# A change to a kernel

A Trainium2 kernel in raw Bass. Each change is traced through the code before it is run; then its result is given, and at the end why.

## The inputs

From the reference program:

~~~python
D_MODEL = 2048
BATCH = 1
SEQ = 256
DEPTH = 1
CHUNK = 64
MIX_WIDTH = D_MODEL
RET_HEADS = 4
RET_DIM = MIX_WIDTH // 2 // RET_HEADS
RET_WIDTH = RET_HEADS * RET_DIM
ATT_Q_HEADS = 16
ATT_KV_HEADS = 2
ATT_GROUP = ATT_Q_HEADS // ATT_KV_HEADS
ATT_DIM = (MIX_WIDTH - RET_WIDTH) // ATT_Q_HEADS
ATT_WIDTH = ATT_Q_HEADS * ATT_DIM
ATT_KV_WIDTH = ATT_KV_HEADS * ATT_DIM
WINDOW = 128
WINDOW_CHUNKS = WINDOW // CHUNK
D_FF = 5632
CONV_WIDTH = 3
RET_ROT_BASE = 10000.0
EPS = 1e-6
IN_WIDTH = 4 * RET_WIDTH + ATT_WIDTH + 2 * ATT_KV_WIDTH
N_MOD = 6
kernel_name = "hybrid_retention_swa_convglu_adaln"
_drawn_inputs = setup_inputs
def setup_inputs(seed: int = 0) -> dict:
    key = jax.random.key(seed)
    ks = jax.random.split(key, 20)
    f32 = jnp.float32
    n = lambda k, shape, s: jax.random.normal(k, shape, f32) * s
    return {
        "x": n(ks[0], (BATCH, SEQ, D_MODEL), 1.0),
        "c": n(ks[1], (BATCH, D_MODEL), 1.0),
        "w_ada": n(ks[2], (DEPTH, D_MODEL, N_MOD * D_MODEL), 0.5 * D_MODEL ** -0.5),
        "b_ada": n(ks[3], (DEPTH, N_MOD * D_MODEL), 0.02),
        "g_mix": 1.0 + n(ks[4], (DEPTH, D_MODEL), 0.05),
        "w_in": n(ks[5], (DEPTH, D_MODEL, IN_WIDTH), D_MODEL ** -0.5),
        "b_in": n(ks[6], (DEPTH, IN_WIDTH), 0.02),
        "sinks": n(ks[7], (DEPTH, ATT_Q_HEADS), 1.0),
        "w_out": n(ks[8], (DEPTH, MIX_WIDTH, D_MODEL), MIX_WIDTH ** -0.5),
        "g_ffn": 1.0 + n(ks[9], (DEPTH, D_MODEL), 0.05),
        "w_up": n(ks[10], (DEPTH, D_MODEL, 2 * D_FF), D_MODEL ** -0.5),
        "w_conv": n(ks[11], (DEPTH, CONV_WIDTH, D_FF), CONV_WIDTH ** -0.5),
        "b_conv": n(ks[12], (DEPTH, D_FF), 0.02),
        "w_down": n(ks[13], (DEPTH, D_FF, D_MODEL), D_FF ** -0.5),
        "w_final_ada": n(ks[14], (D_MODEL, 2 * D_MODEL), 0.5 * D_MODEL ** -0.5),
        "b_final_ada": n(ks[15], (2 * D_MODEL,), 0.02),
        "g_final": 1.0 + n(ks[16], (D_MODEL,), 0.05),
    }
def setup_inputs(seed=0):
    import zlib
    import numpy as np
    out = dict(_drawn_inputs(seed))
    spreads = {}
    factors = {'g_mix': 4.289, 'b_in': 6.597, 'sinks': 8.0, 'g_ffn': 3.695, 'b_conv': 8.0}
    for name, (base, spread) in spreads.items():
        noise = np.random.default_rng([zlib.crc32(name.encode()), seed]).standard_normal(out[name].shape)
        drawn = base * np.exp(spread * noise) if base else spread * noise
        out[name] = __import__('jax').numpy.asarray(drawn.astype(out[name].dtype))
    for name, factor in factors.items():
        out[name] = (out[name] * factor).astype(out[name].dtype)
    return out
~~~

## The kernel

This version passes the check below. Parts that the changes do not touch are left out, as marked.

~~~python
from contextlib import ExitStack
import numpy as np
import concourse.bass as bass
from concourse import mybir
F32 = mybir.dt.float32
F32R = mybir.dt.float32r
ALU = mybir.AluOpType
ACT = mybir.ActivationFunctionType
P = 128
D, S, FF = 2048, 256, 5632
CHUNK = 64
KT = D // P
TT = S // P
RH, RD = 4, 256
AH, AKV, AD = 16, 2, 64
FT = FF // P
EPS = 1e-6
GW = 1024
RING = 4
# ... lines 20 to 26 left out
STEP_RQB = 4 * FRONT
STEP_RK, STEP_RV, STEP_RG, STEP_WO0, STEP_WO1, STEP_UP = (STEP_RQB + KT // 2 + KT * i for i in range(6))
HEAD_BANK = (5, 6, 7, 4)
UG = FF // (GW // 2)
STEP_DN = STEP_UP + UG * KT
STEPS = STEP_DN + 2 * FT
LOOP = 8
# ... lines 34 to 39 stand in the diff
    with ctx:
        def sb(name, shape, dt=F32):
            return ctx.enter_context(nc.sbuf_tensor(name, shape, dt))
        def sem(name):
            return ctx.enter_context(nc.semaphore(name))
# ... lines 45 to 54 left out
        ident = sb("ident", [P, P])
        ones = sb("ones", [P, P])
        c_act = sb("c_act", [P, KT])
        c_pad = sb("c_pad", [P, KT, 32])
# ... lines 59 to 67 left out
        smx = sb("smx", [P, 6, 16])
        aqT = arena[:, 0:2048].rearrange("p (i s) -> p i s", s=S)
        k2 = arena[:, 2048:2560].rearrange("p (i s) -> p i s", s=S)
        av = arena[:, 2560:2816].rearrange("p (t d) -> p t d", d=P)
        cs = arena[:, 2816:3328].rearrange("p (i s) -> p i s", s=S)
        p0 = arena[:, 3328:4352].rearrange("p (h k) -> p h k", k=P)
        p1 = arena[:, 4352:6400].rearrange("p (h k) -> p h k", k=S)
# ... lines 75 to 83 left out
        avT = arena[:, 11520:11520 + S]
# ... lines 85 to 94 left out
        ps = ctx.enter_context(nc.psum_tensor("ps", [P, 8, 512], F32))
# ... lines 96 to 105 left out
        ada_in = [sem(f"ada_in{i}") for i in range(2 * RING)]
        bias_in = sem("bias_in")
        hi_ready = sem("hi_ready")
        lo_ready = sem("lo_ready")
        step_done = sem("step_done")
# ... lines 111 to 116 stand in the diff
        cact_ready = sem("cact_ready")
        ones_ready = sem("ones_ready")
# ... lines 119 to 128 left out
        aq_ready = sem("aq_ready")
        k2_ready = sem("k2_ready")
        vt_ps = sem("vt_ps")
        av_ready = sem("av_ready")
# ... lines 133 to 135 left out
        sc_ps = sem("sc_ps")
        sc_done = sem("sc_done")
        nm_ready = sem("nm_ready")
        exp_done = sem("exp_done")
        esink = sem("esink")
        p_norm = sem("p_norm")
        pt_ps = sem("pt_ps")
        pt_done = sem("pt_done")
        pt_used = sem("pt_used")
        att_ready = sem("att_ready")
# ... lines 146 to 180 left out
            return raw[:, raw_slot(step), step % 2 * GW:(step % 2 + 1) * GW]
        def raw_value(step):
# ... lines 183 to 198 stand in the diff
            return job % 4 if job < JOB_GT2 else (job - JOB_GT2) % 4
# ... lines 200 to 205 stand in the diff
        def _(sp):
            def load(chunk, src, k=2):
# ... lines 208 to 214 left out
            sp.dma_start(ident[:, :], eye[:, :]).then_inc(rows_in, 16)
# ... lines 216 to 288 left out
            sp.dma_start(g_fin, g_final.rearrange("(a n) -> a n", a=1).broadcast_to([P, D])).then_inc(gfin_in, 16)
# ... lines 290 to 298 left out
        def _(pool):
# ... lines 300 to 302 left out
            def column(job):
                if job < JOB_SH2:
                    return job * 512
                part = {JOB_SH2: 3 * D, JOB_SC2: 4 * D, JOB_GT1: 2 * D, JOB_GT2: 5 * D, JOB_FSC: D, JOB_FSH: 0}
                return part[job - job % 2] + (job % 2) * GW
            def start_acc(job):
                a, col = acc[:, acc_of(job), :], column(job)
                before = [j for j in range(job) if acc_of(j) == acc_of(job)]
                if before and before[-1] < JOB_GT1:
                    pool.wait_ge(ada_red, before[-1] + 1)
                elif before:
# ... lines 314 to 323 stand in the diff
                    pool.dma_start(a[0:1, :], b_final_ada[col:col + GW].rearrange("(a n) -> a n", a=1)).then_inc(bias_in, 16)
            def load_unit(job, k, slot):
                col, dst = column(job), ada_of_slot(slot).rearrange("p (a n) -> p a n", a=1)
                if job < JOB_SH2:
                    src = ada_2k[:, bass.ds(k, 1), :, col:col + 512]
                    dst = dst.rearrange("p a (s n) -> p a s n", s=2)
                else:
                    src = (ada_k if job < JOB_FSC else fin_k)[:, bass.ds(k, 1), col:col + GW]
                pool.dma_start(dst, src).then_inc(ada_in[slot], 16)
            def eight_units(job, turn):
                for i in range(2 * RING):
                    if i % 2 == 0 and (job or turn):
                        pool.wait_ge(ada_pe, turn * RING + (PAIRS * job - RING + i // 2 + 1))
# ... lines 337 to 347 stand in the diff
            nc.gpsimd.memset(pick[:, :], 0.0).then_inc(ones_ready, 1)
            pool.wait_ge(ones_ready, 2)
            for j in range(4):
                nc.gpsimd.memset(pick[32 * j:32 * (j + 1), j % 2:j % 2 + 1], 1.0).then_inc(ones_ready, 1)
            pool.wait_ge(ones_ready, 6)
# ... lines 353 to 374 stand in the diff
                act.wait_ge(raw_in[raw_slot(step)], raw_value(step))
                if step >= RING:
                    act.wait_ge(step_done, step - RING + 1)
                nc.scalar.activation(whi[:, step % RING, :], raw_of(step), ACT.Copy).then_inc(hi_ready, 1)
            def hi_turn(i, step0, steps):
# ... lines 380 to 382 left out
                nc.scalar.activation(whi[:, i % RING, :], raw_of(step0 + i),
                                     ACT.Copy).then_inc(hi_ready, 1)
# ... lines 385 to 387 left out
            def modulate(k, kind, src, tmp_base, h_base):
                if k >= 2:
                    act.wait_ge(hlo_ready, h_base + k - 1)
                nc.scalar.activation(mod_tmp[:, k % 2, :], src, ACT.Identity, scale=mod_col[:, kind, k:k + 1],
                                     bias=mod_col[:, kind + 1, k:k + 1]).then_inc(tmp_ready, 1)
                act.wait_ge(tmp_ready, tmp_base + k + 1)
                nc.scalar.activation(hhi[:, k, :], mod_tmp[:, k % 2, :], ACT.Copy).then_inc(hhi_ready, 1)
# ... lines 395 to 422 left out
            def queries():
                act.wait_ge(step_done, AQ_STEPS[-1] + 1)
                for i in range(8):
                    nc.scalar.activation(aqT[:, i, :], ps[:, i // 2, (i % 2) * S:(i % 2 + 1) * S], ACT.Identity,
                                         bias=conv_col2[:, 2 * FT + i:2 * FT + i + 1]).then_inc(aq_ready, 1)
# ... lines 428 to 433 left out
            def key_heads():
                act.wait_ge(step_done, STEP_RQB)
                for head in range(AKV):
                    src = slice(AD * head, AD * (head + 1))
                    for half in range(2):
                        nc.scalar.activation(k2[AD * half:AD * (half + 1), head, :], ps[src, 4, 0:S], ACT.Identity,
                                             bias=conv_col2[src, 2 * FT + 8:2 * FT + 9]).then_inc(k2_ready, 1)
                nc.scalar.activation(avT, ps[:, 4, S:2 * S], ACT.Identity,
                                     bias=conv_col2[:, 2 * FT + 9:2 * FT + 10]).then_inc(k2_ready, 1)
            def exps(batch, part):
                act.wait_ge(nm_ready, 2 * batch + 2)
                for i in range(8 * part, 8 * part + 8):
                    pt = (p0, p1)[i % 2][:, i // 2, :]
                    nc.scalar.activation(pt, pt, ACT.Exp, bias=smx[:, 2, i:i + 1], scale=AD ** -0.5,
# ... lines 448 to 456 stand in the diff
                if n >= 2:
                    act.wait_ge(pt_used, n - 1)
                nc.scalar.activation(pT[:, h % 2, :], ps[:, h % 2, 0:320], ACT.Copy).then_inc(pt_done, 1)
# ... lines 460 to 467 left out
            def mix_hi(b):
                act.wait_ge(mixt_ps, b + 1)
                nc.scalar.activation(hhi[:, 2 * b:2 * b + 2, :].rearrange("p k s -> p (k s)"), ps[:, 4 + b, :],
                                     ACT.Copy).then_inc(hhi_ready, 1)
            for p in range(STEP_WO0 - STEP_RQB):
# ... lines 473 to 475 left out
                elif p == 2:
                    key_heads()
                elif p == 3:
                    retention_in(RQA_STEPS[-1] + 1, qT, 0, rq_raw, range(2))
                elif p == 10:
                    retention_in(STEP_RK, qT, 0, rq_raw, range(2, RH))
                elif p in (11, 12):
                    exps(0, p - 11)
                elif p == 26:
# ... lines 485 to 490 stand in the diff
                    probs_out(0, p - 16)
# ... lines 492 to 499 left out
                if 51 <= p < 55:
                    i = p - 51
                    act.wait_ge(att_ready, 2 * i + 2)
# ... lines 503 to 597 left out
        def _(dve):
            links = [0]
            def link(ins):
                links[0] += 1
                ins.then_inc(dve_link, 1)
                dve.wait_ge(dve_link, links[0])
# ... lines 604 to 611 left out
            def ada_row(a, w, c_col):
                nc.vector.scalar_tensor_tensor(a, w, c_col, a, ALU.mult, ALU.add).then_inc(ada_acc, 1)
            def ada(job, k):
# ... lines 615 to 637 stand in the diff
                        ins = nc.vector.tensor_copy(dst, src)
# ... lines 639 to 645 stand in the diff
            def h_lo(k, base):
                dve.wait_ge(hhi_ready, base + k + 1)
                return nc.vector.tensor_tensor(hlo[:, k, :], mod_tmp[:, k % 2, :], hhi[:, k, :],
                                               ALU.subtract).then_inc(hlo_ready, 1)
            def rstd_of(dst, src, n):
                link(nc.vector.tensor_scalar(dst, src, 1.0 / n, EPS, ALU.mult, ALU.add))
                nc.vector.reciprocal(dst, dst).then_inc(var_ready, 1)
            dve.wait_ge(ssq_ready, 2)
            rstd_of(rstd[:, 0:2], ssq[:, 0:2], D)
            dve.wait_ge(rstd_ready, 1)
            for t in range(TT):
                nc.vector.tensor_scalar(xn1[:, t, :], xb[:, t, :], rstd[:, t:t + 1], None, ALU.mult).then_inc(xn_ready, 1)
# ... lines 658 to 663 left out
            for dst, col, count in ((g_col[:, :, :].rearrange("p i k -> p (i k)"), 0, 2 * KT), (conv_col[:, :], 32, 2 * FT),
                                    (conv_col2[:, :], 128, 2 * FT + 10),
                                    (rqk_col[:, :, :].rearrange("p e h -> p (e h)"), 256, 16)):
# ... lines 667 to 673 stand in the diff
                pe_rows(job)
                mod_cols(job, 7, 8 * job)
# ... lines 676 to 679 left out
                    if job == 3 and i > 3:
                        unit(i - 4)
# ... lines 682 to 688 stand in the diff
                if i == 0:
                    dve.wait_ge(raw_done, 2 * RH)
# ... lines 691 to 693 left out
                    ins = nc.vector.tensor_tensor(rot_tmp[:, 0], od, sin, ALU.mult)
                elif i == 1:
                    ins = nc.vector.tensor_tensor(rot_tmp[:, 1], ev, sin, ALU.mult)
                elif i == 2:
                    dve.wait_ge(rot_done, n + 2)
                    ins = nc.vector.tensor_tensor(ev, ev, cos, ALU.mult)
                elif i == 3:
                    ins = nc.vector.tensor_tensor(od, od, cos, ALU.mult)
                elif i == 4:
                    dve.wait_ge(rot_done, n + 3)
                    ins = nc.vector.tensor_tensor(ev, ev, rot_tmp[:, 0], ALU.subtract)
                else:
                    dve.wait_ge(rot_done, n + 4)
                    ins = nc.vector.tensor_tensor(od, od, rot_tmp[:, 1], ALU.add)
# ... lines 708 to 716 stand in the diff
                sk = sink_b[:, 8 * batch:8 * batch + 8].rearrange("p (h a) -> p h a", a=1).broadcast_to([P, 8, 2])
                def pair(r):
                    return smx[:, r, :].rearrange("p (h a) -> p h a", a=2)
# ... lines 720 to 740 stand in the diff
            for p in range(STEP_WO0 - STEP_RQB):
# ... lines 742 to 754 stand in the diff
                    for i in range(3 * (p - 25), min(3 * (p - 24), 16)):
                        scores_out(1, i)
                    if p == 30:
# ... lines 758 to 771 stand in the diff
                    t = p - 42
                    for b in range(2):
                        nc.vector.tensor_tensor(v_sb[:, t, b * 512:(b + 1) * 512], ps[:, 4 + 2 * t + b, :],
                                                gate[:, b * 512:(b + 1) * 512], ALU.add).then_inc(v_ready, 1)
                elif p in (47, 49, 51, 53):
# ... lines 777 to 779 left out
                    nc.vector.tensor_tensor(sT[:, h, :], ps[:, 4 + h, 0:384], dec[:, h, :], ALU.mult).then_inc(st_ready, 1)
# ... lines 781 to 785 left out
            for i in range(KT):
                lo(STEP_WO0 + i)
                if i == 2:
                    dve.wait_ge(step_done, STEP_WO0)
                    for n in range(4):
                        t, b = n // 2, n % 2
                        nc.vector.tensor_tensor(g_sb[:, t, b * 512:(b + 1) * 512], ps[:, n, :],
                                                gate[:, GW + b * 512:GW + (b + 1) * 512], ALU.add).then_inc(g_raw, 1)
# ... lines 794 to 796 left out
                elif i in (5, 6):
                    dve.wait_ge(rstd_ready, 2)
                    dve.wait_ge(g_ready, 2)
                    for n in range(4 * (i - 5), 4 * (i - 5) + 4):
                        h, t = n // 2, n % 2
                        g = g_sb[:, t, h * RD:(h + 1) * RD]
                        nc.vector.scalar_tensor_tensor(g, ps[:, 4 + h, t * RD:(t + 1) * RD], rstd[:, n:n + 1], g,
                                                       ALU.mult, ALU.mult).then_inc(mix_ready, 1)
# ... lines 805 to 810 left out
                for _ in range(units_at(STEP_WO0 - STEP_RQB + i)):
                    unit(units)
                    units += 1
            def residual(n, bank0, part, gt_base, res_tmp):
                t, b = (n % 4) // 2, 2 * (n // 4) + n % 2
                dve.wait_ge(gt_ready, gt_base + b + 1)
                link(nc.vector.tensor_tensor(res_tmp, ps[:, bank0 + n % 4, :], gate[:, b * 512:(b + 1) * 512], ALU.mult))
                xs = xb[:, t, b * 512:(b + 1) * 512]
                nc.vector.tensor_tensor(xs, xs, res_tmp, ALU.add).then_inc(part, 1)
                dve.wait_ge(part, n + 1)
            dve.wait_ge(x_again, 16)
            for i in range(KT):
# ... lines 823 to 829 stand in the diff
                lo(step)
            for n in range(4, 8):
                dve.wait_ge(*((out_ps, n - 3) if n < 7 else (step_done, STEP_UP)))
                residual(n, 4, x1_part, 0, res1_tmp)
            def total_rstd(done):
                dve.wait_ge(done, 8)
                s = ssq[:, 8:16].rearrange("p (g t b) -> p t g b", g=2, t=2)
                half = ssq[:, 0:4].rearrange("p (t b) -> p t b", t=2)
                link(nc.vector.tensor_tensor(half, s[:, :, 0, :], s[:, :, 1, :], ALU.add))
                link(nc.vector.tensor_tensor(rstd[:, 0:2].rearrange("p (t b) -> p t b", b=1), half[:, :, 0:1], half[:, :, 1:2],
                                             ALU.add))
# ... lines 841 to 845 left out
            for b in range(4):
                cb = slice(b * 512, (b + 1) * 512)
                nc.vector.tensor_scalar(xn[:, 0, cb], xb[:, 0, cb], rstd[:, 0:1], None, ALU.mult).then_inc(xn2_dve, 1)
# ... lines 849 to 933 left out
            for t in range(TT):
                for q in range(2):
# ... lines 936 to 941 left out
                    else:
                        link(nc.vector.scalar_tensor_tensor(xs, xs, rstd[:, t:t + 1], g_fin[:, GW:D], ALU.mult, ALU.mult))
                        nc.vector.tensor_tensor(blocks, blocks, ps[:, 2:4, :], ALU.add).then_inc(y_ready, 1)
        @block.tensor
        def _(pe):
# ... lines 947 to 950 left out
            def columns(slot, k, start, bank_of, cols=None, order=range(4), free=None):
                for b in order:
                    if free and free[b]:
                        pe.wait_ge(*free[b])
                    for m in (2 * b, 2 * b + 1):
                        c0 = cols(m) if cols else slice(m * P, (m + 1) * P)
                        last = passes(bank_of(b)[:, (m % 2) * S:(m % 2 + 1) * S],
                                      (whi[:, slot, c0], wlo[:, slot, c0]), (hhi[:, k, :], hlo[:, k, :]),
                                      start and m % 2 == 0, True)
                last.then_inc(step_done, 1)
            def tokens(slot, k, start, bank0, order=range(4), free=None, final=False):
                for n in order:
# ... lines 963 to 965 left out
                    ts, cb = slice(t * P, (t + 1) * P), slice(b * 512, (b + 1) * 512)
                    last = passes(ps[:, bank0 + n, :], (hhi[:, k, ts], hlo[:, k, ts]),
                                  (whi[:, slot, cb], wlo[:, slot, cb]), start, True)
                    if final and n < 3:
# ... lines 970 to 980 stand in the diff
            def sum_rows(job, bank0, done):
                pe.wait_ge(ada_acc, rows_before(job + 1))
                for b in range(2):
# ... lines 984 to 998 stand in the diff
            pe.wait_ge(cact_ready, 2)
            for n in range(4):
                ada_pair(0, n)
            pe.wait_ge(rows_in, 16 * 9)
            pe.wait_ge(xn_ready, TT)
            for k in range(KT):
                if k == 14:
                    pe.wait_ge(xt_even, 1)
                for t in range(TT):
                    c0 = (k % 2) * S + t * P
                    last = nc.tensor.transpose(ps[:, x_bank(k // 2), c0:c0 + P], xn1[:, t, k * P:(k + 1) * P], ident[:, :])
                if k % 2:
                    last.then_inc(xt_ps, 1)
            pe.wait_ge(xt_even, 4)
            pe.wait_ge(xt_odd, 4)
            for col, n, src in ((0, 2 * KT, rows[0:2 * KT, 0, 0:P]), (32, 2 * FT, rows[0:2 * FT, 1, 0:P]),
                                (128, 2 * FT + 10, rows[0:2 * FT + 10, 2, 0:P]), (256, 8, rows[0:8, 3, 0:RD:2]),
                                (264, 8, rows[0:8, 3, 1:RD:2])):
                nc.tensor.transpose(ps[:, 4, col:col + n], src, ident[0:n, 0:n]).then_inc(cols_ps, 1)
            def keys_values(n):
                pe.wait_ge(lo_ready, AK_STEPS[n] + 1)
                slot = AK_STEPS[n] % RING
                for i in range(AK_TILES):
                    k, c0 = AK_TILES * n + i, i * AKV_W
                    for part in range(2):
                        c = slice(c0 + part * P, c0 + (part + 1) * P)
                        last = passes(ps[:, 4, part * S:(part + 1) * S], (whi[:, slot, c], wlo[:, slot, c]),
# ... lines 1026 to 1032 left out
            def two_heads(step, k0, heads, free=None):
                pe.wait_ge(lo_ready, step + 1)
                slot = step % RING
                for h in heads:
                    if free and h == heads[-1]:
                        pe.wait_ge(*free)
                    for kk in range(2):
                        for e in range(2):
                            first = kk * (GW // 2) + (h - heads[0]) * RD
                            c = slice(first + e, first + RD, 2)
                            last = passes(ps[:, HEAD_BANK[h], e * S:(e + 1) * S], (whi[:, slot, c], wlo[:, slot, c]),
# ... lines 1044 to 1050 left out
            for job in range(4):
# ... lines 1052 to 1062 left out
                if job < 3:
                    ada_pair(job + 1, 2)
                att_queries(k + 2)
                if job < 3:
                    ada_pair(job + 1, 3)
                att_queries(k + 3)
                if job < 3:
                    for n in range(4, 8):
                        ada_pair(job + 1, n)
                two_heads(RQA_STEPS[2 * job + 1], k + 2, (0, 1))
# ... lines 1073 to 1089 stand in the diff
                nc.tensor.matmul(o[:, P:2 * P], v1, pr[:, 192:320], start=False, stop=False, skip_group_check=True)
                last = nc.tensor.matmul(o[:, P:P + 64], v0, pr[:, P:192], start=False, stop=True, skip_group_check=True)
                last.then_inc(pt_used, 1)
            def att_head(batch, h):
                n = 8 * batch + h
                if h < 8:
                    pe.wait_ge(p_norm, 16 * batch + 2 * h + 2)
                    if h >= 2:
                        pe.wait_ge(pt_done, n - 1)
                    bank = ps[:, h % 2, :]
                    nc.tensor.transpose(bank[:, 0:P], p0[:, h, :], ident[:, :])
                    nc.tensor.transpose(bank[:, P:192], p1[0:64, h, 0:P], ident[0:64, 0:64])
                    nc.tensor.transpose(bank[:, 192:320], p1[:, h, P:2 * P], ident[:, :]).then_inc(pt_ps, 1)
                if h:
                    att_values(batch, h - 1)
            def ret_scores(h):
                for m, cols in ((0, slice(0, S)), (1, slice(P, S))):
                    o = ps[:, 4 + h, m * S:m * S + cols.stop - cols.start]
                    for e in range(2):
                        last = nc.tensor.matmul(o, kT[:, h, e, m * P:(m + 1) * P], qT[:, h, e, cols],
                                                start=m == 0 and e == 0, stop=e == 1, skip_group_check=True)
                last.then_inc(st_ps, 1)
            def ret_values(h):
# ... lines 1113 to 1116 left out
                nc.tensor.matmul(o[:, RD:2 * RD], sT[:, h, P:2 * P], v0, start=False, stop=False, skip_group_check=True)
                nc.tensor.matmul(o[:, RD:2 * RD], sT[:, h, S:S + P], v1, start=False, stop=True, skip_group_check=True)\
                    .then_inc(o_ps, 1)
            freed = {STEP_RK: [(rq_raw, 2 * h + 2) for h in range(RH)],
                     STEP_RV: [(rk_raw, 2 * HEAD_BANK.index(4 + n) + 2) for n in range(4)],
                     STEP_RG: [(mod_ready, 6), (pt_done, 16), (att_ready, 7), (att_ready, 8)]}
            pe.wait_ge(mod_ready, 4)
            for p in range(STEP_WO0 - STEP_RQB):
                step, k = STEP_RQB + p, (p - KT // 2) % KT
                order = (1, 2, 3, 0) if step in (STEP_RV, STEP_RG) else range(4)
                if step < STEP_RK:
                    two_heads(step, 2 * p, (2, 3), None if p else (k2_ready, 5))
                else:
                    pe.wait_ge(lo_ready, step + 1)
                    if step < STEP_RV:
                        columns(step % RING, k, k == 0, lambda b: ps[:, HEAD_BANK[b], :], split_dims, order, freed.get(step))
                    elif step < STEP_RG:
# ... lines 1134 to 1149 stand in the diff
                    if p == 22:
                        pe.wait_ge(att_ready, 4)
# ... lines 1152 to 1163 stand in the diff
                        pe.wait_ge(v_ready, 4)
                    ret_scores((p - 44) // 2)
                elif p in (49, 51, 53, 55):
                    ret_values((p - 49) // 2)
            for i in range(KT):
# ... lines 1169 to 1172 left out
                if i in (5, 6):
                    for b in (2 * (i - 5), 2 * (i - 5) + 1):
                        pe.wait_ge(mix_ready, 2 * b + 2)
                        for j in range(4):
                            k, t = 2 * b + j // 2, j % 2
                            last = nc.tensor.transpose(ps[:, 4 + b, j * P:(j + 1) * P], g_sb[:, t, k * P:(k + 1) * P],
                                                       ident[:, :])
                        last.then_inc(mixt_ps, 1)
# ... lines 1181 to 1190 left out
            def x_tiles(k0):
# ... lines 1192 to 1196 left out
                for k in (k0, k0 + 1):
                    for t in range(TT):
                        c0 = (k % 2) * S + t * P
                        last = nc.tensor.transpose(ps[:, (k // 2) % 4, c0:c0 + P], xn[:, t, k * P:(k + 1) * P], ident[:, :])
# ... lines 1201 to 1274 left out
~~~

## The check

Each version is built for the chip and then run in the instruction-level simulator with its race detector on. The run must end, and the outputs must be finite and agree with the reference within bounds. A version can fail by a data race, a semaphore race, a deadlock, NaN or inf, wrong values, a read of memory that it has not written, or a refusal by the build. The simulator fills memory that was never written with NaN and refuses most reads of bytes that still belong to an earlier tile.

## Change 1, to the kernel above

~~~diff
--- before.py
+++ after.py
@@ -34,6 +34,10 @@
 ADA_PAIRS = 4
 JOB_SH2, JOB_SC2, JOB_GT1, JOB_GT2, JOB_FSC, JOB_FSH = 4, 6, 8, 10, 12, 14
 JOBS = 16
+JOB_DVE = JOB_SH2 + 1
+MIXED = [(JOB_DVE + n // KT, n % KT, False) if i < 4 else (JOB_SH2, 2 * g + i - 4, True)
+         for g in range(KT // 2) for i, n in enumerate([4 * g, 4 * g + 1, 4 * g + 2, 4 * g + 3, 0, 0])]
+PAIR_AT = [4 * n + 1 for n in range(KT // 2)]
 def build(nc, x, c, w_ada, b_ada, g_mix, w_in, b_in, sinks, w_out, g_ffn, w_up, w_conv, b_conv,
           w_down, w_final_ada, b_final_ada, g_final, rot, decay, masks, eye, out):
     ctx = ExitStack()
@@ -111,6 +115,8 @@
         acc_zero = sem("acc_zero")
         ada_acc = sem("ada_acc")
         ada_pe = sem("ada_pe")
+        ada_rows = sem("ada_rows")
+        den_ready = sem("den_ready")
         pad_zero = sem("pad_zero")
         ada_red = sem("ada_red")
         mod_ready = sem("mod_ready")
@@ -183,16 +189,22 @@
             chunks = range(raw_slot(step), step // 2 + 1, RING)
             return sum(32 if STEP_UP <= 2 * chunk < STEP_DN or 2 * chunk < STEP_RQB else 16 for chunk in chunks)
         def rows_before(job):
-            return job if type(job) is int and job < JOB_SH2 else KT * job - 15 * JOB_SH2
+            return KT * job - KT * JOB_DVE
         def bias_value(job):
-            return 32 * (job + 1) if type(job) is int and job < JOB_SH2 else 16 * job + 16 * (JOB_SH2 + 1)
+            return 32 * (job + 1) if type(job) is int and job <= JOB_SH2 else 16 * job + 16 * (JOB_DVE + 1)
         PAIRS = KT // 2
+        def mixed_at(job, k):
+            return [(j, n) for j, n, _ in MIXED].index((job, k))
         def ada_slot(job, k):
-            return k % (2 * RING) if job < JOB_SH2 else k % RING
+            return k % (2 * RING) if job < JOB_SH2 else mixed_at(job, k) % RING if job <= JOB_SC2 else k % RING
         def ada_of_slot(slot):
             return ada_raw[:, slot, :] if slot < RING else ada_more[slot - RING]
         def ada_value(job, k):
-            return 16 * (2 * job + k // 8 + 1) if job < JOB_SH2 else 16 * (4 * job - 8 + k // RING + 1)
+            if job < JOB_SH2:
+                return 16 * (2 * job + k // 8 + 1)
+            if job <= JOB_SC2:
+                return 16 * (2 * JOB_SH2 + mixed_at(job, k) // RING + 1)
+            return 16 * (4 * job - 8 + k // RING + 1)
         def x_bank(b):
             return (0, 1, 2, 3, 4, 5, 6, 0)[b]
         def acc_of(job):
@@ -200,6 +212,8 @@
         def mod_parts(job):
             if job < JOB_SH2:
                 return [(1, 4 * job, 4, slice(0, 8, 2)), (0, 4 * job, 4, slice(1, 8, 2))]
+            if job == JOB_SH2:
+                return [(3, 0, 4, slice(0, 8, 2)), (3, 4, 4, slice(1, 8, 2))]
             return [(3 if job < JOB_SC2 else 2, 8 * (job % 2), 8, slice(0, 8))]
         H_ATT, H_RET, H_UP, H_ACT = KT, KT + 4, KT + 8, 2 * KT + 8
         @block.sync
@@ -314,10 +328,10 @@
                     pool.wait_ge(gt_ps, 2 * (before[-1] - JOB_GT1 + 1))
                 nc.gpsimd.memset(a, 0.0).then_inc(acc_zero, 1)
                 pool.wait_ge(acc_zero, job + 1)
-                if job < JOB_SH2:
+                if job <= JOB_SH2:
                     for j in range(2):
-                        pool.dma_start(a[32 * j:32 * j + 1, 0:512], b_ada[0:1, j * D + col:j * D + col + 512])\
-                            .then_inc(bias_in, 16)
+                        first = col + j * (D if job < JOB_SH2 else 512)
+                        pool.dma_start(a[32 * j:32 * j + 1, 0:512], b_ada[0:1, first:first + 512]).then_inc(bias_in, 16)
                 elif job < JOB_FSC:
                     pool.dma_start(a[0:1, :], b_ada[0:1, col:col + GW]).then_inc(bias_in, 16)
                 else:
@@ -337,11 +351,21 @@
                     load_unit(job, turn * 8 + i, i)
             def four_units(job, turn):
                 for i in range(RING):
-                    if job == JOB_SH2 and type(turn) is int:
-                        pool.wait_ge(ada_pe, PAIRS * JOB_SH2 - RING + i // 2 + 1)
+                    pool.wait_ge(ada_acc, turn * RING + (rows_before(job) - RING + i + 1))
+                    load_unit(job, turn * RING + i, i)
+            def mixed_units():
+                for u, (job, k, _) in enumerate(MIXED):
+                    if u < RING:
+                        pool.wait_ge(ada_pe, PAIRS * JOB_SH2 - RING + u // 2 + 1)
                     else:
-                        pool.wait_ge(ada_acc, turn * RING + (rows_before(job) - RING + i + 1))
-                    load_unit(job, turn * RING + i, i)
+                        slot_free(u - RING)
+                    load_unit(job, k, u % RING)
+            def slot_free(u):
+                job, k, on_pe = MIXED[u]
+                if on_pe:
+                    pool.wait_ge(ada_pe, PAIRS * JOB_SH2 + k // 2 + 1)
+                else:
+                    pool.wait_ge(ada_acc, rows_before(job) + k + 1)
             nc.gpsimd.memset(c_pad[:, :, :], 0.0).then_inc(pad_zero, 1)
             start_acc(0)
             nc.gpsimd.memset(ones[:, :], 1.0).then_inc(ones_ready, 1)
@@ -353,22 +377,32 @@
             def next_acc(job):
                 pool.wait_ge(bias_in, bias_value(job))
                 start_acc(job + 1)
-            early = (0, 1, 2, 4, 5, 6, 8)
-            for job in range(JOBS):
-                if job in (0, JOB_SH2):
-                    (four_units if job else eight_units)(job, 0)
-                if job in early:
+            eight_units(0, 0)
+            next_acc(0)
+            eight_units(0, 1)
+            for job in range(1, JOB_SH2):
+                next_acc(job)
+                with pool.Fori(0, 2) as turn:
+                    eight_units(job, turn)
+                if job == JOB_SH2 - 1:
+                    next_acc(JOB_SH2)
+                    next_acc(JOB_DVE)
+            mixed_units()
+            for job in range(JOB_SC2, JOBS - 1):
+                early = job in (JOB_SC2, JOB_GT1)
+                if early:
                     next_acc(job)
-                if job == 0:
-                    eight_units(0, 1)
-                elif job < JOB_SH2:
-                    with pool.Fori(0, 2) as turn:
-                        eight_units(job, turn)
-                else:
-                    with pool.Fori(1 if job == JOB_SH2 else 0, KT // RING) as turn:
+                if job == JOB_SC2 + 1:
+                    for i in range(RING):
+                        slot_free(len(MIXED) - RING + i)
+                        load_unit(job, i, i)
+                if job > JOB_SC2:
+                    with pool.Fori(1 if job == JOB_SC2 + 1 else 0, KT // RING) as turn:
                         four_units(job, turn)
-                if job not in early and job < JOBS - 1:
+                if not early:
                     next_acc(job)
+            with pool.Fori(0, KT // RING) as turn:
+                four_units(JOBS - 1, turn)
         @block.scalar
         def _(act):
             def hi(step):
@@ -448,9 +482,14 @@
                                          accum_out=smx[:, 3, i:i + 1]).then_inc(exp_done, 1)
                 if part:
                     nc.scalar.activation(smx[:, 4, :], smx[:, 4, :], ACT.Exp).then_inc(esink, 1)
+            def normalise(batch, part):
+                act.wait_ge(den_ready, batch + 1)
+                for i in range(4 * part, 4 * part + 4):
+                    pt = (p0, p1)[i % 2][:, i // 2, :]
+                    nc.scalar.activation(pt, pt, ACT.Copy, scale=smx[:, 5, i:i + 1]).then_inc(p_norm, 1)
             def att_tile(n):
                 act.wait_ge(pt_used, 2 * n + 2)
-                nc.scalar.activation(aqT[:, n, :], ps[:, 2 + n % 2, 0:S], ACT.Copy).then_inc(att_ready, 1)
+                nc.scalar.activation(aqT[:, n, :], ps[:, 2 + (n % 2 if n >= 4 else 0), 0:S], ACT.Copy).then_inc(att_ready, 1)
             def probs_out(batch, h):
                 n = 8 * batch + h
                 act.wait_ge(pt_ps, n + 1)
@@ -485,6 +524,10 @@
                     retention_in(STEP_RV, kT, 1, rk_raw)
                 elif p in (32, 33):
                     exps(1, p - 32)
+                elif 13 <= p < 17:
+                    normalise(0, p - 13)
+                elif 34 <= p < 38:
+                    normalise(1, p - 34)
                 elif p == 41:
                     act.dma_start(dec, decay[:, :, :]).then_inc(dec_in, 16)
                 if 16 <= p < 24:
@@ -615,23 +658,24 @@
                 if k == 0:
                     dve.wait_ge(bias_in, bias_value(job))
                 dve.wait_ge(ada_in[ada_slot(job, k)], ada_value(job, k))
-                dve.wait_ge(ada_acc, rows_before(job) + k)
+                if rows_before(job) + k:
+                    dve.wait_ge(ada_acc, rows_before(job) + k)
                 ada_row(acc[:, acc_of(job), :], ada_of_slot(ada_slot(job, k)), c_act[:, k:k + 1])
             def pe_rows(job):
                 dve.wait_ge(bias_in, bias_value(job))
                 dve.wait_ge(ada_pe, PAIRS * (job + 1))
                 a = acc[:, acc_of(job), 0:512]
-                nc.vector.tensor_tensor(a, ps[:, 7, :], a, ALU.add).then_inc(ada_acc, 1)
+                nc.vector.tensor_tensor(a, ps[:, 7 if job < JOB_SH2 else 3, :], a, ALU.add).then_inc(ada_rows, 1)
             def ada_turn(job, buf, turn, i):
                 if i == 0:
-                    dve.wait_ge(bias_in, job * 16 + 16 * (JOB_SH2 + 1))
-                dve.wait_ge(ada_in[i], job * 64 + turn * 16 + ada_value(JOB_SH2, 0) - 64 * JOB_SH2)
+                    dve.wait_ge(bias_in, bias_value(job))
+                dve.wait_ge(ada_in[i], job * 64 + turn * 16 + ada_value(JOB_GT2, 0) - 64 * JOB_GT2)
                 dve.wait_ge(ada_acc, rows_before(job) + turn * RING + i)
                 ada_row(acc[:, bass.ds(buf, 1), :], ada_raw[:, i:i + 1, :], c_act[:, bass.ds(turn * RING + i, 1)])
             def mod_cols(job, bank, col0):
                 dve.wait_ge(ada_red, job + 1)
                 parts = mod_parts(job)
-                for kind, k, count, cols in parts:
+                for n, (kind, k, count, cols) in enumerate(parts):
                     src = ps[:, bank, col0:col0 + 8][:, cols]
                     dst = mod_col[:, kind, k:k + count]
                     if kind % 2:
@@ -639,7 +683,7 @@
                     else:
                         ins = nc.vector.scalar_tensor_tensor(dst, src, 1.0, g_col[:, kind // 2, k:k + count],
                                                              ALU.add, ALU.mult)
-                    if kind == parts[-1][0]:
+                    if n == len(parts) - 1:
                         ins.then_inc(mod_ready, 1)
                     else:
                         link(ins)
@@ -667,7 +711,7 @@
                 nc.vector.tensor_copy(dst, ps[:, 4, col:col + count]).then_inc(cols_ready, 1)
             dve.wait_ge(cols_ready, 4)
             def unit(n):
-                ada(4 + n // KT, n % KT)
+                ada(JOB_DVE + n // KT, n % KT)
             for step in range(3):
                 lo(step)
             for job in range(4):
@@ -682,7 +726,7 @@
             def values_out():
                 dve.wait_ge(const_in, 16 * 2)
                 dve.wait_ge(vt_ps, 1)
-                nc.vector.tensor_copy(av.rearrange("p t d -> p (t d)"), ps[:, 3, 0:2 * P]).then_inc(av_ready, 1)
+                nc.vector.tensor_copy(av.rearrange("p t d -> p (t d)"), ps[:, 2, 0:2 * P]).then_inc(av_ready, 1)
             def rotate(dst, raw_done, n, i):
                 ev, od = dst[:, :, 0, :], dst[:, :, 1, :]
                 cos, sin = (cs[:, j:j + 1, :].broadcast_to([P, RH, S]) for j in range(2))
@@ -708,9 +752,9 @@
                 ins.then_inc(rot_done, 1)
             def scores_out(batch, i):
                 t, n = i % 2, 16 * batch + i
-                dve.wait_ge(sc_ps, n + 1)
+                dve.wait_ge(sc_ps, n - t + 2)
                 pt, mk = ((p0, mask[:, 0:P]), (p1, mask[:, P:P + S]))[t]
-                nc.vector.tensor_tensor_reduce(pt[:, i // 2, :], ps[:, i % 4, 0:(1 + t) * P], mk, 1.0, -3e38,
+                nc.vector.tensor_tensor_reduce(pt[:, i // 2, :], ps[:, i // 2 % 3, t * S:t * S + (1 + t) * P], mk, 1.0, -3e38,
                                                ALU.add, ALU.max, smx[:, 0, i:i + 1]).then_inc(sc_done, 1)
             def maxima(batch):
                 dve.wait_ge(sc_done, 16 * batch + 16)
@@ -720,21 +764,17 @@
                 link(nc.vector.scalar_tensor_tensor(pair(1), pair(0), AD ** -0.5, sk, ALU.mult, ALU.max))
                 nc.vector.tensor_scalar(smx[:, 2, :], smx[:, 1, :], -1.0, None, ALU.mult).then_inc(nm_ready, 1)
                 nc.vector.tensor_tensor(pair(4), sk, pair(1), ALU.subtract).then_inc(nm_ready, 1)
-            def normalise(batch, part):
-                if part == 0:
-                    dve.wait_ge(exp_done, 16 * batch + 16)
-                    dve.wait_ge(esink, batch + 1)
-                    link(nc.vector.tensor_tensor(smx[:, 5, :], smx[:, 3, :], smx[:, 4, :], ALU.add))
-                    link(nc.vector.reciprocal(smx[:, 5, :], smx[:, 5, :]))
-                for i in range(4 * part, 4 * part + 4):
-                    pt = (p0, p1)[i % 2][:, i // 2, :]
-                    nc.vector.tensor_scalar(pt, pt, smx[:, 5, i:i + 1], None, ALU.mult).then_inc(p_norm, 1)
+            def denominators(batch):
+                dve.wait_ge(exp_done, 16 * batch + 16)
+                dve.wait_ge(esink, batch + 1)
+                link(nc.vector.tensor_tensor(smx[:, 5, :], smx[:, 3, :], smx[:, 4, :], ALU.add))
+                nc.vector.reciprocal(smx[:, 5, :], smx[:, 5, :]).then_inc(den_ready, 1)
             def att_lo(i):
                 dve.wait_ge(hhi_ready, H_ATT + i + 1)
                 nc.vector.tensor_tensor(hlo[:, 8 + 2 * i:10 + 2 * i, :], aqT[:, 2 * i:2 * i + 2, :],
                                         hhi[:, 8 + 2 * i:10 + 2 * i, :], ALU.subtract).then_inc(hlo_ready, 1)
-            none_at = (11, 30, 31, 33, 41, 42, 43, 59, 66, 71)
-            two_at = (2, 13, 16, 18, 21, 34, 35, 36, 37, 38, 39, 40, 44, 45, 46, 50)
+            none_at = (7, 11, 24, 26, 30, 32, 33, 42, 45, 52, 57, 59, 63, 65, 68, 70, 71)
+            two_at = (0, 17, 25, 34, 35, 37)
             units = 3
             def units_at(p):
                 return 0 if p in none_at else 2 if p in two_at else 1
@@ -742,13 +782,15 @@
                 lo(STEP_RQB + p)
                 if p == 4:
                     values_out()
-                if 4 <= p < 10:
-                    for i in range(3 * (p - 4), min(3 * (p - 3), 16)):
+                if p == PAIR_AT[-1] + 3:
+                    pe_rows(JOB_SH2)
+                if 5 <= p < 11:
+                    for i in range(3 * (p - 5), min(3 * (p - 4), 16)):
                         scores_out(0, i)
-                    if p == 9:
+                    if p == 10:
                         maxima(0)
-                elif 13 <= p < 17:
-                    normalise(0, p - 13)
+                elif p == 13:
+                    denominators(0)
                 elif 17 <= p < 23:
                     rotate(qT, rq_raw, 0, p - 17)
                 elif 25 <= p < 31:
@@ -758,14 +800,14 @@
                         maxima(1)
                 elif p in (31, 32, 33):
                     rotate(kT, rk_raw, 6, p - 31)
-                elif 34 <= p < 38:
-                    normalise(1, p - 34)
+                elif p == 34:
+                    denominators(1)
                 elif p in (38, 39, 40):
                     rotate(kT, rk_raw, 6, p - 35)
                 elif p == 41:
-                    dve.wait_ge(ada_red, 6)
-                    mod_cols(4, 0, 0)
-                    mod_cols(5, 0, 8)
+                    dve.wait_ge(ada_red, JOB_DVE + 1)
+                    mod_cols(JOB_SH2, 0, 0)
+                    mod_cols(JOB_DVE, 0, 8)
                 elif p in (42, 43):
                     dve.wait_ge(rot_done, 12)
                     dve.wait_ge(step_done, STEP_RG)
@@ -823,7 +865,7 @@
                 lo(STEP_WO1 + i)
                 if i in (4, 6, 8, 10):
                     residual((i - 4) // 2, 0, x1_part, 0, res1_tmp)
-                if units < 6 * KT:
+                if units < 5 * KT:
                     unit(units)
                     units += 1
             for step in range(STEP_UP, STEP_UP + 3):
@@ -970,11 +1012,14 @@
                         last.then_inc(out_ps, 1)
                 last.then_inc(step_done, 1)
             def sum_columns(job, bank, col0):
-                pe.wait_ge(ada_acc, rows_before(job + 1))
-                for i in range(4 if job < JOB_SH2 else 0):
+                if job <= JOB_SH2:
+                    pe.wait_ge(ada_rows, job + 1)
+                else:
+                    pe.wait_ge(ada_acc, rows_before(job + 1))
+                for i in range(4 if job <= JOB_SH2 else 0):
                     last = nc.tensor.matmul(ps[:, bank, col0 + 2 * i:col0 + 2 * i + 2],
                                             acc[:, acc_of(job), i * P:(i + 1) * P], pick[:, :], start=True, stop=True)
-                for i in range(0 if job < JOB_SH2 else 8):
+                for i in range(0 if job <= JOB_SH2 else 8):
                     last = nc.tensor.matmul(ps[:, bank, col0 + i:col0 + i + 1], acc[:, acc_of(job), i * P:(i + 1) * P],
                                             ones[:, 0:1], start=True, stop=True)
                 last.then_inc(ada_red, 1)
@@ -984,15 +1029,19 @@
                     nc.tensor.matmul(ps[:, bank0 + b, :], ones[:, :], acc[:, acc_of(job), b * 512:(b + 1) * 512],
                                      start=True, stop=True).then_inc(done, 1)
             def ada_pair(job, n):
-                if job and n == 0:
-                    pe.wait_ge(mod_ready, job)
+                if n == 0:
+                    if job == JOB_SH2:
+                        pe.wait_ge(aq_ready, 8)
+                    elif job:
+                        pe.wait_ge(mod_ready, job)
+                bank = 7 if job < JOB_SH2 else 3
                 for j in range(2):
                     k = 2 * n + j
                     slot = ada_slot(job, k)
                     pe.wait_ge(ada_in[slot], ada_value(job, k))
                     for b in range(2):
                         row = 32 * (2 * j + b)
-                        last = nc.tensor.matmul(ps[row:row + 32, 7, :], c_pad[:, k, :],
+                        last = nc.tensor.matmul(ps[row:row + 32, bank, :], c_pad[:, k, :],
                                                 ada_of_slot(slot)[:, b * 512:(b + 1) * 512],
                                                 start=n == 0, stop=True, skip_group_check=True)
                 last.then_inc(ada_pe, 1)
@@ -1073,17 +1122,17 @@
             keys_values(3)
             def att_scores(batch, i):
                 n, h, t = 16 * batch + i, i // 2, i % 2
-                if i >= 4:
-                    pe.wait_ge(sc_done, n - 3)
+                if i >= 6 and t == 0:
+                    pe.wait_ge(sc_done, n - 4)
                 half = slice(AD * (h % 2), AD * (h % 2 + 1))
-                nc.tensor.matmul(ps[:, i % 4, 0:(1 + t) * P], aqT[half, 4 * batch + h // 2, t * P:(t + 1) * P],
+                nc.tensor.matmul(ps[:, i // 2 % 3, t * S:t * S + (1 + t) * P], aqT[half, 4 * batch + h // 2, t * P:(t + 1) * P],
                                  k2[half, batch, 0:(1 + t) * P], start=True, stop=True).then_inc(sc_ps, 1)
             def att_values(batch, h):
                 n = 8 * batch + h
                 pe.wait_ge(pt_done, n + 1)
-                if h % 2 == 0 and h >= 4:
-                    pe.wait_ge(att_ready, n // 2 - 1)
-                o = ps[AD * (h % 2):AD * (h % 2 + 1), 2 + (h // 2) % 2, :]
+                if h % 2 == 0 and h >= 2 + 2 * batch:
+                    pe.wait_ge(att_ready, n // 2 - batch)
+                o = ps[AD * (h % 2):AD * (h % 2 + 1), 2 + batch * (h // 2 % 2), :]
                 v0, v1 = (av[:, t, AD * batch:AD * (batch + 1)] for t in range(TT))
                 pr = pT[:, h % 2, :]
                 nc.tensor.matmul(o[:, 0:P], v0, pr[:, 0:P], start=True, stop=True, skip_group_check=True)
@@ -1134,16 +1183,19 @@
                         tokens(step % RING, k, k == 0, 4, order, freed.get(step))
                     else:
                         tokens(step % RING, (8 + k) % KT, k == 0, 0, order, freed.get(step))
-                if 1 <= p < 7:
+                if p in PAIR_AT:
+                    ada_pair(JOB_SH2, PAIR_AT.index(p))
+                if 1 <= p < 8:
                     if p == 1:
                         pe.wait_ge(aq_ready, 8)
                         for t in range(TT):
-                            last = nc.tensor.transpose(ps[:, 3, t * P:(t + 1) * P], avT[:, t * P:(t + 1) * P], ident[:, :])
+                            last = nc.tensor.transpose(ps[:, 2, t * P:(t + 1) * P], avT[:, t * P:(t + 1) * P], ident[:, :])
                         last.then_inc(vt_ps, 1)
                     if p == 2:
                         pe.wait_ge(av_ready, 1)
-                    for i in range(3 * (p - 1), min(3 * p, 16)):
-                        att_scores(0, i)
+                    for i in range(3 * (p - 2), min(3 * (p - 1), 16)):
+                        if p > 1:
+                            att_scores(0, i)
                 elif 13 <= p < 22:
                     att_head(0, p - 13)
                 elif 22 <= p < 28:
@@ -1152,12 +1204,14 @@
                     for i in range(3 * (p - 22), min(3 * (p - 21), 16)):
                         att_scores(1, i)
                 elif 34 <= p < 39:
+                    if p == 34:
+                        pe.wait_ge(ada_rows, JOB_SH2 + 1)
                     for h in range(2 * (p - 34), min(2 * (p - 33), 9)):
                         att_head(1, h)
                 elif p == 39:
                     pe.wait_ge(pt_done, 15)
-                    sum_columns(4, 0, 0)
-                    sum_columns(5, 0, 8)
+                    sum_columns(JOB_SH2, 0, 0)
+                    sum_columns(JOB_DVE, 0, 8)
                 elif p in (44, 46, 48, 50):
                     if p == 44:
                         pe.wait_ge(rot_done, 12)
~~~

### Trace

1. Inventory of the hunks.
 - Constants: `JOB_DVE` = 5. `MIXED` has 48 entries. `PAIR_AT` = 1, 5, ..., 29.
 - Semaphores `ada_rows` and `den_ready` are new.
 - `rows_before`, `bias_value`, `ada_slot` and `ada_value` are renumbered, and `mod_parts` gets a case for job 4.
 - `start_acc` gives job 4 two bias rows (0 and 32).
 - Pool: `mixed_units`, `slot_free` and an unrolled job order.
 - ACT: `normalise` arrives from DVE, and `att_tile` picks new banks.
 - DVE: `pe_rows` reads bank 3 for job 4, `values_out` reads bank 2, scores are paired in banks 0..2, `denominators` is new, and the unit schedule changes.
 - PE: job 4 pairs go to bank 3, scores start one step later, and `att_values` gets new banks and waits.

2. Do the load counts agree? Jobs 0..3 load each of slots 0..3 eight times, to 128. `MIXED` index u uses slot u % 4, and `16 * (2 * JOB_SH2 + mixed_at // RING + 1)` runs from 144 to 320. Job 7 k=0 waits for 16*(28-8+1) = 336, the next value. For job 12, `ada_turn` gives 768+528-640 = 656, and `ada_value(12,0)` is 16*41 = 656. The counts agree.

3. Bias counts: job 4 gives 160, job 5 gives 80+96 = 176, job 6 gives 192, and job 10 gives 256 = 5*32+6*16. `acc_zero` still rises once per job, because the unrolled order is start_acc(4) before job 3's loads, 5 and 6 after them, then 7 before job 7's loads. Accumulator reuse: start_acc(4), (5), (6) and (7) wait `ada_red` 1, 2, 3 and 4; start_acc(8) waits 5 and start_acc(9) waits 6.

4. Slot reuse: u = 0,1 wait `ada_pe` 29 and u = 2,3 wait 30, the job 3 pairs that read slots 0..3. Afterwards `slot_free(u - 4)` names the reader. u = 4 and 5 wait `ada_acc` 1 and 2; u = 8 (DVE unit 6) waits `ada_pe` 33. Job 7 begins with `slot_free(44..47)`: units 30 and 31, then pair 7 twice. Its turn 1 waits `ada_acc` 33, and rows_before(7) is 32. Each overwrite follows its reader.

5. Can the mixed order deadlock? Pair g on PE at p = 4g+1 needs DVE unit 4g+1; unit 4g+6 needs pair g. The DVE count after each p, from 3, is p0 5, p1 6, p2 7, p5 10, p6 11, p10 14, p12 15, p15 18, p18 22, p22 26, p27 30, p29 32.
 - Pair 1 (p5) needs unit 5, done at DVE p1. Pair 3 (p13) needs unit 13, at p10. Pair 7 (p29) needs unit 29, at p27.
 - In the other direction, unit 6 at DVE p2 needs PE p1, unit 10 at p6 needs PE p5, and unit 30 at p28 needs PE p25.

6. These mix with the score waits. PE p4 issues scores 6, 7, 8, and score 8 waits `sc_done` 4, given by DVE p6 (score 3). If p6's unit ran before its scores, it would need pair 1 at PE p5 and the cycle would close. The line placing units inside this loop is left out; the WO0 loop puts them last, and the printed chain stands directly after `lo`. With units last, DVE p6 gives scores 3..5 on `sc_ps` 6 from PE p3, and PE moves on. PE p6's score 14 needs `sc_done` 10, from DVE p8, whose scores need `sc_ps` 12 from PE p5. Batch 1 repeats this: score 8 at PE p24 needs DVE p26, which has no unit, and score 14 at PE p26 needs DVE p28's first score.

7. Later units: unit 48 (job 8) falls at DVE p48, after PE p39 sums jobs 4 and 5, which start_acc(8) and (9) need. Job 7 ends at p47. The count is 64 after p69, so job 8 ends where the old schedule ended it (old count 80 after p69). Sixteen more units in WO1 reach 80 = `5 * KT`.

8. Scores in shared banks: a pair uses columns 0:128 and 256:512 of bank `i // 2 % 3`. DVE waits `n - t + 2`, so both matmuls have finished. Reuse at i = 6 waits `sc_done` n-4 = 2, the two readers. Each is one start=True matmul; clearing bits leaves the neighbour's data, as the Trainium skill's PSUM page states. The av transposes use bank 2 after `aq_ready` 8, and scores wait `av_ready` at p2, before score 4 writes bank 2 at p3.

9. Bank 3: pair 0 waits `aq_ready` 8, covering the last query read of bank 3. Four 32-row quadrants each start at n = 0 and accumulate through pair 7. Batch 0 scores and values avoid bank 3. DVE p32 waits `ada_pe` 40, and PE p34 waits `ada_rows` 5 before batch 1 values reach bank 3. No overlap remains.

10. Job 4 values: rows 0 and 64 hold b=0, rows 32 and 96 hold b=1, matching `pick` by j % 2; the biases sit in rows 0 and 32. Output column 2i+b is model tile 4b+i, exactly what `(3, 0, 4, slice(0,8,2))` and `(3, 4, 4, slice(1,8,2))` read. `mod_ready` rises once, on the last part.

11. `att_values` batch 0 uses only bank 2: h = 2 waits `att_ready` 1, h = 6 waits 3. Batch 1: h = 4 (n=12) waits 5 and h = 6 waits 6; tiles 4..7 alternate 2, 3. The tighter wait at PE p16 needs att_tile(0) on ACT before probs_out(0,4) at ACT p20, because that needs PE p17. The call to `att_tile` is left out. Its input is complete after PE p15, so a place at ACT p18 or p19 would serve; the printed lines show no later one.

12. `normalise` on ACT: per-partition scale operands are legal there. `den_ready` follows `exp_done` 16, which covers read-after-write on p0/p1. The batch 1 overwrite of smx[:, 5] follows `exp_done` 32, from ACT instructions after normalise(0); the skill gives ACT as strict FIFO. ACT p13 waits DVE p13, which waits ACT p12: no cycle. At p16 `normalise` stands before `probs_out`. Batch 1 heads 2q and 2q+1 are released at ACT p34+q.

13. PE p39: job 4 waits `ada_rows` 5 and job 5 waits `ada_acc` 16, reached at DVE p13. The RG frees still match: bank 2 by `att_ready` 7, bank 3 by 8.

14. Every printed count and bank closes. The riskiest new access is bank 3 shared between queries, job 4 pairs and batch 1 values, closed by `pe.wait_ge(aq_ready, 8)` and `pe.wait_ge(ada_rows, JOB_SH2 + 1)`. What remains is a deadlock through the unseen place of `att_tile` or of the units. The forecast is a pass.

Verdict before the run: it passes the check (chance of passing: 80 in 100).

### Result

The version passed the check.

## Why change 1 passed

A near version failed with a data race:

~~~text
PsumBankConflict: PSUM bank conflict (core 0): DVE READ(ps) and the earlier PE WRITE(ps) both use PSUM bank 0, partitions 0-31, and nothing orders them: the earlier instruction is PE instruction #933 and engine DVE is only synchronized with PE instructions through #932.
Prior Instruction I-6265 :  PE Matmult out=[dt.float32@ps_set+256:[[4096, 128], [1, 256]]] in=[dt.float32@arena_set+2048:[[12288, 64], [1, 256]], dt.float32@arena_set+128:[[12288, 64], [1, 128]]] start_tensor_calc=True stop_tensor_calc=True tile_size=(64, 128) tile_position=(0, 0)  update:S[sc_ps]++1
[cut]
~~~

From that version to this one (the hunks that bear on the fault; 7 others are left out):

~~~diff
--- before.py
+++ after.py
@@ -747,5 +753,5 @@
             def scores_out(batch, i):
                 t, n = i % 2, 16 * batch + i
-                dve.wait_ge(sc_ps, n + 1)
+                dve.wait_ge(sc_ps, n - t + 2)
                 pt, mk = ((p0, mask[:, 0:P]), (p1, mask[:, P:P + S]))[t]
                 nc.vector.tensor_tensor_reduce(pt[:, i // 2, :], ps[:, i // 2 % 3, t * S:t * S + (1 + t) * P], mk, 1.0, -3e38,
@@ -1116,6 +1123,6 @@
             def att_scores(batch, i):
                 n, h, t = 16 * batch + i, i // 2, i % 2
-                if i >= 6:
-                    pe.wait_ge(sc_done, n - 5)
+                if i >= 6 and t == 0:
+                    pe.wait_ge(sc_done, n - 4)
                 half = slice(AD * (h % 2), AD * (h % 2 + 1))
                 nc.tensor.matmul(ps[:, i // 2 % 3, t * S:t * S + (1 + t) * P], aqT[half, 4 * batch + h // 2, t * P:(t + 1) * P],
~~~

The likeliest break is the new pairing of scores in one PSUM bank. `att_scores` puts t=0 at columns 0:128 and t=1 at columns 256:512 of bank `i // 2 % 3`, on all 128 partitions. PE issues both, and DVE reads each with its own instruction.

The near version's message names this place. The PE write at `ps_set+256` with 256 columns, `aqT` columns from 128 and `update:S[sc_ps]++1` is score 1 of batch 0. DVE was synchronised only through #932, likely score 0. There `dve.wait_ge(sc_ps, n + 1)` let the t=0 read start at count 1 while score 1 was writing bank 0.

Here `dve.wait_ge(sc_ps, n - t + 2)` asks for 2 at both scores of the first pair, so both writes are complete. The reverse direction is closed by `if i >= 6 and t == 0` with `sc_done, n - 4`: score 6 waits for 2, both reads of bank 0. The near version waited for `n - 5`, which is 1 at score 6, leaving score 1's read open (not run to a message).

The deciding rule is that a bank and partition quadrant is guarded as a whole, whatever the columns. The message applies it, and the Trainium skill's PSUM page states it: disjoint columns of one bank still collide. Before the change each score had its own bank, `i % 4`, so `n + 1` sufficed.

On a chip. No chip run of this version is shown, and a pass in the simulator leaves that open.

The trace in hindsight. The forecast was right. Step 8 decided it: it states that `n - t + 2` means both matmuls have finished, and that `sc_done` 2 covers both readers at i = 6. Step 14 named bank 3 as the riskiest access, while the near version failed on the score pair that step 8 had closed. Steps 6, 11 and 14 rested on left-out lines: the place of the units within a DVE step, and the call to `att_tile`. The pass settles both doubts for the simulator: neither placement deadlocks.

To carry over. When two matmul outputs that had separate PSUM banks are packed into one on the same partitions, and PE issues both before either is read, check that each reader waits for both writes and that the next write to the bank waits for both reads, even though the columns are disjoint.
